# A change to a kernel

A Trainium2 kernel in Tile. Each change is traced through the code before it is run; then its result is given, and at the end why.

## The inputs

From the reference program:

~~~python
D_MODEL = 1024
BATCH = 1
SEQ = 1024
DEPTH = 2
CHUNK = 64
LEFT_CHUNKS = 8
BAND_CHUNKS = LEFT_CHUNKS + 1
BAND = BAND_CHUNKS * CHUNK
HEAD_DIM = 64
MIX_WIDTH = D_MODEL
RWKV_WIDTH = MIX_WIDTH // 2
ATT_WIDTH = MIX_WIDTH - RWKV_WIDTH
RWKV_HEADS = RWKV_WIDTH // HEAD_DIM
ATT_HEADS = ATT_WIDTH // HEAD_DIM
DECAY_LORA = 64
AAA_LORA = 64
GATE_LORA = 128
RWKV_COLS = 3 * RWKV_WIDTH + DECAY_LORA + AAA_LORA + GATE_LORA
IN_COLS = RWKV_COLS + 3 * ATT_WIDTH
MAX_REL = 2 * CHUNK
CONV_WIDTH = 31
D_FF = 4 * D_MODEL
NORM_EPS = 1e-6
LN_EPS = 1e-5
GN_EPS = 64e-5
kernel_name = "rwkv7_chunkattn_conformer_hybrid"
_drawn_inputs = setup_inputs
def setup_inputs(seed: int = 0) -> dict:
    key = jax.random.key(seed)
    ks = jax.random.split(key, 40)
    nrm = lambda i, shape, scale: jax.random.normal(ks[i], shape, jnp.float32) * scale
    gain = lambda i, n: 1.0 + 0.05 * jax.random.normal(ks[i], (n,), jnp.float32)
    return {
        "x": nrm(0, (BATCH, SEQ, D_MODEL), 1.0),
        "l0_norm_mix": gain(1, D_MODEL),
        "l0_w_in": nrm(2, (D_MODEL, IN_COLS), D_MODEL ** -0.5),
        "l0_shift_mu": jax.random.uniform(ks[3], (RWKV_COLS,), jnp.float32),
        "l0_w0": jax.random.uniform(ks[4], (RWKV_WIDTH,), jnp.float32, -6.0, 1.0),
        "l0_w2": nrm(5, (DECAY_LORA, RWKV_WIDTH), DECAY_LORA ** -0.5),
        "l0_a0": nrm(6, (RWKV_WIDTH,), 0.1),
        "l0_a2": nrm(7, (AAA_LORA, RWKV_WIDTH), AAA_LORA ** -0.5),
        "l0_g2": nrm(8, (GATE_LORA, RWKV_WIDTH), GATE_LORA ** -0.5),
        "l0_k_k": 0.85 + nrm(9, (RWKV_WIDTH,), 0.05),
        "l0_k_a": 1.0 + nrm(10, (RWKV_WIDTH,), 0.05),
        "l0_r_k": nrm(11, (RWKV_WIDTH,), 0.1),
        "l0_lnx_w": gain(12, RWKV_WIDTH),
        "l0_lnx_b": nrm(13, (RWKV_WIDTH,), 0.02),
        "l0_rel_bias": nrm(14, (ATT_HEADS, 2 * MAX_REL + 1), 0.5),
        "l0_w_out": nrm(15, (MIX_WIDTH, D_MODEL), MIX_WIDTH ** -0.5),
        "l0_norm_ffn": gain(16, D_MODEL),
        "l0_ffn_up": nrm(17, (D_MODEL, D_FF), D_MODEL ** -0.5),
        "l0_ffn_down": nrm(18, (D_FF, D_MODEL), D_FF ** -0.5),
        "l1_norm_mix": gain(19, D_MODEL),
        "l1_pw1": nrm(20, (D_MODEL, 2 * D_MODEL), D_MODEL ** -0.5),
        "l1_pw1_b": nrm(21, (2 * D_MODEL,), 0.02),
        "l1_dw": nrm(22, (CONV_WIDTH, D_MODEL), CONV_WIDTH ** -0.5),
        "l1_dw_b": nrm(23, (D_MODEL,), 0.02),
        "l1_ln_w": gain(24, D_MODEL),
        "l1_ln_b": nrm(25, (D_MODEL,), 0.02),
        "l1_pw2": nrm(26, (D_MODEL, D_MODEL), D_MODEL ** -0.5),
        "l1_pw2_b": nrm(27, (D_MODEL,), 0.02),
        "l1_norm_ffn": gain(28, D_MODEL),
        "l1_ffn_up": nrm(29, (D_MODEL, D_FF), D_MODEL ** -0.5),
        "l1_ffn_down": nrm(30, (D_FF, D_MODEL), D_FF ** -0.5),
        "final_norm": gain(31, D_MODEL),
    }
def setup_inputs(seed=0):
    import zlib
    import numpy as np
    out = dict(_drawn_inputs(seed))
    spreads = {}
    factors = {'l0_a0': 3.435,
     'l0_k_k': 2.949,
     'l0_lnx_w': 2.683,
     'l0_lnx_b': 6.647,
     'l1_norm_mix': 8.028,
     'l1_pw1_b': 18.493,
     'l1_dw_b': 15.161,
     'l1_ln_b': 7.519,
     'l1_pw2_b': 5.18,
     'l1_ln_w': 3.009}
    for name, (base, spread) in spreads.items():
        noise = np.random.default_rng([zlib.crc32(name.encode()), seed]).standard_normal(out[name].shape)
        drawn = base * np.exp(spread * noise) if base else spread * noise
        out[name] = __import__('jax').numpy.asarray(drawn.astype(out[name].dtype))
    for name, factor in factors.items():
        out[name] = (out[name] * factor).astype(out[name].dtype)
    return out
~~~

## The kernel

This version passes the check below. Parts that the changes do not touch are left out, as marked.

~~~python
import math
from contextlib import ExitStack, contextmanager, nullcontext
import concourse.bass as bass
import concourse.tile as tile
from concourse import mybir
from concourse._compat import with_exitstack
F32 = mybir.dt.float32
F32R = mybir.dt.float32r
AF = mybir.ActivationFunctionType
ALU = mybir.AluOpType
AX = mybir.AxisListType
P = 128
D = 1024
SEQ = 1024
T = 512
KT = 8
KH = 4
C = 64
RT = 256
NCH = RT // C
RW = 512
DFF = 4096
TAPS = 31
EXTW = 767
KEYS = 640
RING = 768
RWKV_TILES = 14
Q0, K0, V0 = 14, 18, 22
VECS = [
# ... lines 30 to 33 left out
VOFF = {}
# ... lines 35 to 38 left out
NVEC = _o
CONSTS = [("ident", 128), ("bones", 128), ("mask", 128), ("xinit", 128), ("scan1", NCH * (C + 1))]
COFF = {}
# ... lines 42 to 45 left out
NCONST = _o
LINE = 32
RUN = 6, 12, 6
def whole(n):
    return -(-n // LINE) * LINE
@with_exitstack
def encoder_trunk(ctx: ExitStack, tc: tile.TileContext, x, vecs, consts, ext, w2a2, g2, w_in, w_out,
                  up0, dn0, pw1, pw2, up1, dn1, out):
    nc = tc.nc
    PS = bass.MemoryType.PSUM
    cpool = ctx.enter_context(tc.tile_pool(name="cpool", bufs=1))
    xpool = ctx.enter_context(tc.tile_pool(name="xpool", bufs=8))
    spool = ctx.enter_context(tc.tile_pool(name="spool", bufs=8))
    wpool = ctx.enter_context(tc.tile_pool(name="wpool", bufs=2))
    dpool = ctx.enter_context(tc.tile_pool(name="dpool", bufs=2))
    tiny = ctx.enter_context(tc.tile_pool(name="tiny", bufs=1))
    dram = ctx.enter_context(tc.tile_pool(name="dram", bufs=1, space=bass.MemoryType.DRAM))
# ... lines 63 to 67 left out
    def psum(tag):
        return ps[tag].tile([P, T], F32, tag=tag, name=tag)
    @contextmanager
    def banks(**counts):
        with ExitStack() as st:
            for tag, n in counts.items():
                ps[tag] = st.enter_context(tc.tile_pool(name="ps_" + tag, bufs=n, space=PS, reuse_waits="tile"))
            yield
    cst = cpool.tile([P, whole(NCONST)], F32, tag="cst", name="cst")
    nc.scalar.dma_start(cst[:, 0:P], consts[:, 0:P])
    nc.scalar.dma_start(cst[:, P:NCONST], consts[:, P:])
    vec = cpool.tile([P, whole(VOFF["dw"])], F32, tag="vec", name="vec")
    nc.scalar.dma_start(vec[:, 0 : VOFF["dw"]], vecs[:, 0 : VOFF["dw"]])
    def con(name, lo=0, n=None):
        n = dict(CONSTS)[name] if n is None else n
        return cst[:, COFF[name] + lo : COFF[name] + lo + n]
    def v(name, j):
        return vec[:, VOFF[name] + j : VOFF[name] + j + 1]
    ident, bones = con("ident"), con("bones")
    ones = cpool.tile([P, P], F32, tag="ones", name="ones")
    nc.gpsimd.memset(ones[:], 1.0)
    small = cpool.tile([P, LINE], F32, tag="small", name="small")
# ... lines 90 to 96 left out
    OMM = VOFF["dw"]
# ... lines 98 to 102 left out
    offd = cpool.tile([P, 4, 16], F32, tag="offd", name="offd")
# ... lines 104 to 107 left out
    cent = cpool.tile([P, C], F32, tag="cent", name="cent")
    nc.vector.tensor_tensor(out=cent[:], in0=ident[:, 0:C], in1=ident[:, C:P], op=ALU.add)
    nc.vector.tensor_scalar(cent[:], cent[:], -1.0 / C, None, op0=ALU.add)
    sfin = cpool.tile([P, 4, C], F32, tag="sfin", name="sfin")
    nc.gpsimd.memset(sfin[:], 0.0)
    pd = [dram.tile([P, SEQ], F32, tag=f"pd{i}", name=f"pd{i}") for i in range(Q0)]
    vd = dram.tile([SEQ, RW], F32, tag="vd", name="vd")
    ph = {i: dram.tile([P, SEQ], F32, tag=f"ph{i}", name=f"ph{i}") for i in range(Q0, V0)}
    pl = {i: dram.tile([P, SEQ], F32, tag=f"pl{i}", name=f"pl{i}") for i in range(Q0, V0)}
    yd = [dram.tile([P, SEQ], F32, tag=f"yd{i}", name=f"yd{i}") for i in range(KT)]
    xd = [[dram.tile([P, T], F32, tag=f"xd{h}_{i}", name=f"xd{h}_{i}") for i in range(KT)] for h in range(2)]
    level = {"run": 10, "support": 1_000_000, "mixer": 2_000_000, "attn": 3_000_000, "dense": 4_000_000}
    class At:
        def __init__(self, name):
            self.name = name
        def __enter__(self):
            self.save = tc.cur_priority
            tc.cur_priority = level[self.name]
        def __exit__(self, *a):
            level[self.name] = tc.cur_priority
            tc.cur_priority = self.save
    runs = {"n": 0, "size": 1, "head": None}
    def dense(*a, **k):
        lead = runs["n"] % runs["size"] == 0
        with At("dense" if lead else "run"):
            ins = nc.tensor.matmul(*a, **k)
        if lead:
            runs["head"] = ins
        else:
            tc.add_manual_dep(ins.ins, runs["head"].ins.name,
                              mybir.DependencyInfo(mybir.DependencyClass.NoSync, mybir.DependencyReason.DATA),
                              reason="dense steps in runs")
        runs["n"] += 1
    class Visit:
        def __init__(self, ready=None):
            self.last, self.ready = None, ready
        def __call__(self, issue, *a, **k):
            with At("run") if self.last is not None else nullcontext():
                ins = issue(*a, **k)
            if self.last is None and self.ready is not None:
                tc.add_manual_dep(ins.ins, self.ready.ins.name,
                                  mybir.DependencyInfo(mybir.DependencyClass.Sync, mybir.DependencyReason.DATA),
                                  reason="a visit begins when its last bank is free")
            if self.last is not None:
                tc.add_manual_dep(ins.ins, self.last.ins.name,
                                  mybir.DependencyInfo(mybir.DependencyClass.NoSync, mybir.DependencyReason.DATA),
                                  reason="one visit to an array shape")
            self.last = ins
    def run_of(n):
        runs.update(n=0, size=n)
    def boost():
        return At("support")
    def tmp(tag="t1"):
        return dpool.tile([P, T], F32, tag=tag, name=tag)
    def split(src, k, scale=None):
        pool = extra[0] if extra[0] is not None and k < 2 else spool
        hi = pool.tile([P, T], F32R, tag="xh", name="xh")
        lo = pool.tile([P, T], F32R, tag="xl", name="xl")
        if scale is None:
            nc.scalar.copy(hi[:], src)
            nc.vector.tensor_tensor(out=lo[:], in0=src, in1=hi[:].bitcast(F32), op=ALU.subtract)
        else:
            nc.scalar.activation(hi[:], src, AF.Copy, scale=scale)
            nc.vector.scalar_tensor_tensor(out=lo[:], in0=src, scalar=scale, in1=hi[:].bitcast(F32),
                                           op0=ALU.mult, op1=ALU.subtract)
        return hi, lo
    ALL = slice(0, T)
    class Stat:
        def __init__(self, pool=None, pre="", ps=None):
            self.acc, self.pool, self.pre, self.ps, self.r = None, pool or dpool, pre, ps or "d", None
        def add(self, src, cols=ALL):
            if self.acc is None:
                self.acc = self.pool.tile([P, T], F32, tag=self.pre + "acc", name="acc", bufs=1)
                nc.scalar.activation(self.acc[:], src, AF.Square)
            else:
                sq = self.pool.tile([P, T], F32, tag=self.pre + "t2", name="t2")
                nc.scalar.activation(sq[:, cols], src[:, cols], AF.Square)
                nc.vector.tensor_tensor(out=self.acc[:, cols], in0=self.acc[:, cols], in1=sq[:, cols], op=ALU.add)
        def sums(self, eps_col=0):
            q = psum("o" if wide[0] and self.ps == "d" else self.ps)
            with At("dense") if wide[0] else nullcontext():
                for j in range(4):
                    nc.tensor.matmul(q[:, j : j + 1], self.acc[:, j * P : (j + 1) * P], ones[:, 0:1], start=True, stop=True)
            c = tiny.tile([P, 4], F32, tag="rc", name="rc", bufs=4)
            nc.vector.tensor_scalar(c[:], q[:, 0:4], 1.0 / D, kc[:, eps_col : eps_col + 1], op0=ALU.mult, op1=ALU.add)
            nc.vector.reciprocal(out=c[:], in_=c[:])
            nc.scalar.activation(c[:], c[:], AF.Sqrt)
            self.part = q, c
        def spread(self):
            q, c = self.part
            with At("dense") if wide[0] else nullcontext():
                for j in range(4):
                    nc.tensor.transpose(q[:, j * P : (j + 1) * P], c[:, j : j + 1].to_broadcast([P, P]), ident)
            self.r = self.pool.tile([P, T], F32, tag=self.pre + "rstd", name="rstd", bufs=1)
            nc.scalar.copy(self.r[:], q[:])
        def rstd(self, eps_col=0):
            if self.r is None:
                self.sums(eps_col)
                self.spread()
            return self.r
    def weight_part(src, n):
        raw = wpool.tile([P, KH, P], F32, tag="wr", name="wr", bufs=4)
        nc.sync.dma_start(raw[:].rearrange("p a b -> p (a b)").rearrange("p (k n) -> p k n", n=n),
                          src.rearrange("(k p) n -> p k n", p=P))
        hi = wb[0].tile([P, KH, P], F32R, tag="wh", name="wh")
        lo = wb[0].tile([P, KH, P], F32R, tag="wl", name="wl")
        nc.scalar.copy(hi[:], raw[:])
        nc.vector.tensor_tensor(out=lo[:], in0=raw[:], in1=hi[:].bitcast(F32), op=ALU.subtract)
        return hi, lo
    def weights(w, row0, m):
        return [weight_part(w[row0 + k0 * P : row0 + (k0 + KH) * P, P * m : P * m + P], P) for k0 in range(0, KT, KH)]
    SPARE = ["d", "d", "a", "a"]
    def gemm(w, row0, mts, rhs, evac, st=None, first=(), taper=False, after=None, halves=False):
        mts = list(mts)
        step = 2 if wide[0] else 1
# ... lines 223 to 226 left out
        if taper:
            cuts = (slice(0, T // 2), slice(T // 2, T)) if halves else (ALL,)
            units[-1:] = [([m], c) for c in cuts for m in units[-1][0]]
        held, late_m, loaded = [], [], {}
        def tail():
            with boost():
                for m, c in late_m:
                    after(m, c)
            late_m.clear()
        def flush():
            with boost():
                for m, c, q in held:
                    evac(m, q, c)
            held.clear()
        def get(m):
            if m not in loaded:
                loaded[m] = weights(w, row0, m)
            return loaded[m]
        for i, (grp, cols) in enumerate(units):
            with boost():
                ws = [first[i]] if i < len(first) else [get(m) for m in grp]
            qs = [psum(SPARE[i] if first and i < len(SPARE) else "d") for _ in grp]
            for k in range(KT):
                if i == 1 and k == 6 and late is not None:
# ... lines 251 to 274 left out
    IN_ORDER = [12, 13] + [t for j in range(4) for t in (j, 4 + j, 8 + j)] + list(range(14, 22))
    def load_x(h, xrp, out=None):
        raws = [xrp.tile([P, KT * P], F32, tag="xr", name="xr", bufs=4) for _ in range(4)]
        def fetch(lo, hi):
            for t in range(4):
                nc.sync.dma_start(raws[t][:, lo:hi], x[h * T + t * P : h * T + (t + 1) * P, lo:hi])
# ... lines 281 to 291 left out
        for k in range(KT):
            q = psum("w" if k % 2 else "a") if h == 0 else psum("w")
            for t in range(4):
                nc.tensor.transpose(q[:, t * P : (t + 1) * P], raws[t][:, k * P : (k + 1) * P], ident)
            if h == 0:
                rhs.append(split(q[:], k, v("g0", k)))
                xt = xpool.tile([P, T], F32, tag="x", name="x")
                if k % 2:
                    nc.vector.tensor_copy(xt[:], q[:])
                else:
                    nc.scalar.copy(xt[:], q[:])
                xs.append(xt)
            else:
                xt = xrp.tile([P, T], F32, tag="xo", name="xo", bufs=2)
                nc.scalar.copy(xt[:], q[:])
                nc.sync.dma_start(xd[1][k][:], xt[:])
                st.add(xt[:])
# ... lines 309 to 311 left out
    def reload_x(h, lp):
        rhs = []
        with boost():
            for k in range(KT):
                xt = lp.tile([P, T], F32, tag="xo", name="xo", bufs=4)
                nc.sync.dma_start(xt[:], xd[h][k][:])
                rhs.append(split(xt[:], k, v("g0", k)))
        return rhs
    def w_in_gemm(h, rhs, st, first=()):
        def evac(m, q, cols):
# ... lines 322 to 326 left out
            else:
                nc.vector.tensor_tensor(out=s[:], in0=q[:], in1=rstd[:], op=ALU.mult)
            ts = slice(h * T, (h + 1) * T)
            if Q0 <= m < V0:
                hi = tmp("t2")
                nc.scalar.copy(hi[:].bitcast(F32R), s[:])
                nc.vector.tensor_tensor(out=s[:].bitcast(F32R), in0=s[:], in1=hi[:], op=ALU.subtract)
                nc.gpsimd.dma_start(ph[m][:, ts], hi[:])
# ... lines 335 to 339 left out
        run_of(RUN[2])
        qs = [psum(tag) for tag in SPARE]
        for k in range(KT):
            with boost():
# ... lines 344 to 346 left out
            for t, q in enumerate(qs):
                ts = slice(t * P, (t + 1) * P)
                dense(q[:], xh[:, ts], hi, start=(k == 0), stop=False)
                dense(q[:], xl[:, ts], hi, start=False, stop=False)
# ... lines 351 to 356 left out
    def rwkv(h, rp, nbuf):
        keep = {}
        for n, w in (("xdt", C), ("wx", C + 1)):
            t = rp.tile([P, whole(NCH * w)], F32, tag=n, name=n)
            t = keep[n] = t[:, 0 : NCH * w].rearrange("p (c t) -> p c t", t=w)
            nc.gpsimd.memset(t, 0.0)
        for i in range(2):
            t = keep["xt", i] = rp.tile([P, NCH, 2, C], F32, tag=f"xt{i}", name=f"xt{i}")
# ... lines 365 to 383 left out
    def rwkv_block(tb, rp, nbuf, keep):
        t0 = tb * RT
        lora_in = {}
        def e(tag="e", bufs=6):
            return rp.tile([P, RT], F32, tag=tag, name=tag, bufs=bufs)
        def load_p(ct):
            t = rp.tile([P, whole(RT + 1)], F32, tag="pt", name="pt", bufs=2)
            if tb == 0:
                nc.gpsimd.memset(t[:, 0:1], 0.0)
                nc.sync.dma_start(t[:, 1 : RT + 1], pd[ct][:, 0:RT])
            else:
                nc.sync.dma_start(t[:, 0 : RT + 1], pd[ct][:, t0 - 1 : t0 + RT])
            return t
        def mix(ct, dst):
            t = load_p(ct)
            d = e()
            nc.scalar.activation(d[:], t[:, 1 : RT + 1], AF.Copy, scale=vec[:, OMM + ct : OMM + ct + 1])
            nc.vector.scalar_tensor_tensor(out=dst, in0=t[:, 0:RT], scalar=v("mu", ct), in1=d[:],
                                           op0=ALU.mult, op1=ALU.add)
        def bank():
            return psum("w")
        def rbank():
            return bank()[:, 0:RT]
        def vbank():
            return psum("v")[:, 0:RT]
        def cbank():
            return psum("c")
        def head_sums(q, src):
            for b in range(RT // P):
                nc.tensor.matmul(q[:, 2 * b : 2 * b + 2], src[:, b * P : (b + 1) * P], bones[:, 0 : C + 1 : C],
                                 start=True, stop=True)
            return tiny.tile([P, 4], F32, tag="hs", name="hs", bufs=3)
        def head_spread(q, r, wide):
            nc.scalar.copy(wide[:].rearrange("p (h c) -> p h c", c=C), r[:].unsqueeze(2).to_broadcast([P, 4, C]))
            for b in range(RT // P):
                nc.tensor.transpose(q[:, b * P : (b + 1) * P], wide[:, b * P : (b + 1) * P], ident)
        def shared():
# ... lines 421 to 423 left out
            sg = rp.tile([P, RT], F32, tag="sg", name="sg", bufs=2)
# ... lines 425 to 428 left out
            for i, s in enumerate((slice(0, C), slice(C, P))):
                o = slice(C - C * i, P - C * i)
                st = lora_in[i] = rp.tile([P, RT], F32R, tag=f"xl{i}", name=f"xl{i}", bufs=1)
                nc.scalar.copy(st[s, :], xwa[s, :])
                nc.vector.tensor_tensor(out=st[o, :], in0=xwa[s, :], in1=st[s, :].bitcast(F32), op=ALU.subtract)
        def prep(hp, u):
            if not lora_in:
                shared()
                yield
            wx = keep["wx"]
            cs = slice(P * hp, P * hp + P)
            r, k = e(), e()
            mix(hp, r[:])
            mix(4 + hp, k[:])
            vp = rp.tile([P, RT], F32, tag="vp", name="vp", bufs=nbuf - 1)
            mix(8 + hp, vp[:])
            yield
            wps = rbank()
            aps = rbank()
            for i, q in enumerate((wps, aps)):
                nc.tensor.matmul(q, lora[i][:, cs], lora_in[i][:], start=True, stop=False)
                nc.tensor.matmul(q, lora[2 + i][:, cs], lora_in[i][:], start=False, stop=True)
            d3 = lambda a: a.rearrange("p (c t) -> p c t", t=C)
            tw = e()
# ... lines 453 to 456 left out
            dx = rp.tile([P, whole(NCH * (C + 1))], F32, tag="dx", name="dx", bufs=1)
            dx = dx[:, 0 : NCH * (C + 1)].rearrange("p (c t) -> p c t", t=C + 1)
            nc.vector.tensor_tensor_scan(dx.rearrange("p c t -> p (c t)"), wx.rearrange("p c t -> p (c t)"),
                                         con("scan1"), 0.0, ALU.mult, ALU.add)
            dinv = e()
            nc.vector.reciprocal(out=d3(dinv[:]), in_=dx[:, :, 1 : C + 1])
            dc = tiny.tile([P, NCH], F32, tag="dc", name="dc", bufs=3)
            nc.gpsimd.tensor_copy(dc[:], dx[:, :, C])
            yield
            ksq = e()
            nc.scalar.activation(ksq[:], k[:], AF.Square, scale=v("k_k", hp))
            sps = rbank()
            inv = head_sums(sps, ksq)
            nc.scalar.activation(inv[:], sps[:, 0:4], AF.Sqrt)
            nc.vector.tensor_scalar(inv[:], inv[:], 1e-12, None, op0=ALU.max)
            nc.vector.reciprocal(out=inv[:], in_=inv[:])
            yield
            head_spread(sps, inv, e())
            yield
            kkn = e()
            nc.vector.scalar_tensor_tensor(out=kkn[:], in0=k[:], scalar=v("k_k", hp), in1=sps,
                                           op0=ALU.mult, op1=ALU.mult)
            ar = rp.tile([P, NCH, 2 * C], F32, tag="ar", name="ar", bufs=nbuf)
# ... lines 480 to 484 left out
            bk = rp.tile([P, NCH, 2 * C], F32, tag="bk", name="bk", bufs=nbuf - 1)
            for lo, off in ((0, 0), (64, C)):
                s = slice(lo, lo + 64)
                nc.vector.scalar_tensor_tensor(out=bk[s, :, off : off + C], in0=d3(aa[s, :]), scalar=0.5,
                                               in1=d3(kkn[s, :]), op0=ALU.mult, op1=ALU.mult)
            nc.scalar.activation(ta[:], ta[:], AF.Identity, bias=half[:, 12 + hp : 13 + hp],
# ... lines 491 to 493 left out
            for lo, off in ((0, C), (64, 0)):
                s = slice(lo, lo + 64)
                nc.vector.tensor_tensor(out=bk[s, :, off : off + C], in0=d3(kp[s, :]), in1=d3(dinv[s, :]), op=ALU.mult)
            yield
            bon = e()
            nc.vector.scalar_tensor_tensor(out=bon[:], in0=r[:], scalar=v("r_k", hp), in1=kp[:],
                                           op0=ALU.mult, op1=ALU.mult)
            bps = rbank()
            nc.tensor.matmul(bps, bones, bon[:], start=True, stop=True)
            bv = rp.tile([P, RT], F32, tag="bv", name="bv", bufs=nbuf)
            freed = nc.vector.tensor_tensor(out=bv[:], in0=bps, in1=vp[:], op=ALU.mult)
            yield
            g = rp.tile([P, NCH, 2, 2, C], F32, tag="g", name="g", bufs=nbuf)
            mask = con("mask").rearrange("p (k t) -> p k t", k=2).unsqueeze(1).to_broadcast([P, 4, 2, C])
            for q4 in range(NCH // 4):
                mb = [bank(), bank()]
                visit = Visit(freed)
                for j in range(4):
                    c = 4 * q4 + j
                    for hd in range(2):
                        s = slice(64 * hd, 64 * hd + 64)
                        visit(nc.tensor.matmul, mb[hd][:, j * P : (j + 1) * P], bk[s, c, :], ar[s, c, :],
                              start=True, stop=True)
                for hd in range(2):
                    nc.vector.tensor_tensor(out=g[:, 4 * q4 : 4 * q4 + 4, :, hd, :],
                                            in0=mb[hd][:].rearrange("p (j k t) -> p j k t", k=2, t=C),
                                            in1=mask, op=ALU.mult)
            msc = dram.tile([2, 16, 16, 16], F32, tag=f"msc{tb}{hp}", name="msc")
# ... lines 522 to 526 left out
            nb = rp.tile([P, 16 * 16], F32, tag="nb", name="nb", bufs=nbuf - 1)
            m0 = msc[:]
            for hd in range(2):
                nc.sync.dma_start(nb[C * hd : C * hd + C, :],
                                  bass.AP(tensor=m0.tensor, offset=m0.offset + 4096 * hd,
                                          ap=[[0, 4], [256, 16], [1, 256]]))
            u.update(hp=hp, g=g, ar=ar, bk=bk, vp=vp, dc=dc, bv=bv, nb=nb)
        def invert(u):
            hp, g, nb = u["hp"], u["g"], u["nb"]
            xi = rp.tile([P, 4, 16], F32, tag="xi", name="xi", bufs=1)
            x0 = con("xinit").rearrange("p (a b) -> p a b", b=32)
            nc.vector.tensor_tensor(out=xi[:], in0=x0[:, :, 0:16], in1=x0[:, :, 16:32], op=ALU.add)
            pairs = nb[:].rearrange("p (s r two) -> p r two s", two=2, r=8)
            fold = rp.tile([P, 8, 16], F32, tag="pr", name="fold", bufs=1)
            nc.vector.tensor_tensor(out=fold[:], in0=pairs[:, :, 0, :],
                                    in1=nb[:, 1 : 1 + 34 * 7 + 1 : 34].unsqueeze(2).to_broadcast([P, 8, 16]),
                                    op=ALU.mult)
            nc.vector.tensor_tensor(out=pairs[:, :, 1, :], in0=pairs[:, :, 1, :], in1=fold[:], op=ALU.add)
            nc.vector.memset(nb[:, 0 : 16 * 16 : 17], 1.0)
            for r in range(8):
                n = 2 * r + 2
                pr = rp.tile([P, 2, 4, 16], F32, tag="pr", name="pr", bufs=1)
                nc.vector.tensor_tensor(out=pr[:, :, :, 0:n],
                                        in0=pairs[:, r, :, 0:n].unsqueeze(2).to_broadcast([P, 2, 4, n]),
                                        in1=xi[:, :, 0:n].unsqueeze(1).to_broadcast([P, 2, 4, n]), op=ALU.mult)
                nc.vector.tensor_reduce(out=xi[:, :, n - 2 : n].rearrange("p j r -> p r j"), in_=pr[:, :, :, 0:n],
                                        op=ALU.add, axis=AX.X)
                if r == 4:
                    yield
            xsc = dram.tile([2, 16, 16, 16], F32, tag=f"xsc{tb}{hp}", name="xsc")
            x0 = xsc[:]
            for hd in range(2):
                nc.sync.dma_start(bass.AP(tensor=x0.tensor, offset=x0.offset + 4096 * hd,
                                          ap=[[64, 4], [256, 16], [1, 64]]),
                                  xi[C * hd : C * hd + C, :, :].rearrange("p a b -> p (a b)"))
            xd16 = keep["xdt"]
            for hd in range(2):
                for b in range(4):
                    p0 = 64 * hd + 16 * b
                    nc.sync.dma_start(xd16[p0 : p0 + 16, :, 16 * b : 16 * b + 16],
                                      xsc[hd, 4 * b : 4 * b + 4, :, :].rearrange("i j r -> j i r"))
            xn = e("e2", 2)
            nc.vector.transpose(out=xn[:], in_=xd16.rearrange("p c t -> p (c t)"))
            blk = lambda a: a.rearrange("p (c t) -> p c t", t=C)
            hs = [slice(0, C), slice(C, P)]
            tq = vbank()
            for c in range(NCH):
                for hd, s in enumerate(hs):
                    nc.tensor.matmul(tq[s, c * C : c * C + C], g[s, c, 0, hd, :], xn[s, c * C : c * C + C],
                                     start=True, stop=True)
            yield
            at = rp.tile([P, RT], F32, tag="at", name="at", bufs=1)
            nc.vector.tensor_tensor(out=blk(at[:]), in0=blk(tq),
                                    in1=offd[:].rearrange("p a b -> p (a b)").unsqueeze(1).to_broadcast([P, NCH, C]),
                                    op=ALU.mult)
            rhs = xd16
            for i in range(3):
                uq = vbank()
                for c in range(NCH):
                    for s in hs:
                        nc.tensor.matmul(uq[s, c * C : c * C + C], at[s, c * C : c * C + C], rhs[s, c, :],
                                         start=True, stop=True)
                yield
                if i < 2:
                    rhs = blk(e("e2", 2)[:])
                    nc.vector.tensor_tensor(out=rhs, in0=blk(uq), in1=xd16, op=ALU.add)
            xt = u["xt"] = keep["xt", hp % 2]
            for hd, s in enumerate(hs):
                nc.vector.tensor_tensor(out=xt[s, :, hd, :], in0=blk(uq)[s, :, :], in1=xd16[s, :, :], op=ALU.add)
        def stacks(u):
            bk, vp = u["bk"], u["vp"]
            bkt = rp.tile([P, NCH, 2, C], F32, tag="bkt", name="bkt", bufs=nbuf - 1)
            vs = rp.tile([P, 2, 2, NCH, C], F32, tag="vs", name="vs", bufs=nbuf - 1)
            u.update(bkt=bkt, vs=vs)
            tp = psum("v")
            for c in range(NCH):
                nc.tensor.transpose(tp[:, c * P : (c + 1) * P], bk[:, c, :], ident)
            nc.scalar.copy(bkt[:].rearrange("p c h t -> p (c h t)"), tp[:])
            yield
            tp = vbank()
            halves = ((0, slice(0, C), slice(C, P)), (1, slice(C, P), slice(0, C)))
            for c in range(NCH):
                for hd, s, o in halves:
                    nc.tensor.matmul(tp[o, c * C : c * C + C], vp[s, c * C : c * C + C], cent[s, :], start=True, stop=True)
            for hd, s, o in halves:
                nc.scalar.copy(vs[o, :, hd, :, :].rearrange("p k c t -> p k (c t)"),
                               tp[o, :].unsqueeze(1).to_broadcast([C, 2, RT]))
            yield
        def late(u):
            g, ar, hp = u["g"], u["ar"], u["hp"]
            for hd in range(2):
                s = slice(64 * hd, 64 * hd + 64)
                nc.scalar.copy(g[s, :, 0, hd, :], ar[s, :, 0:C])
        def chain(u):
            hp, g, ar, dc, bkt, vs, xt = (u[n] for n in ("hp", "g", "ar", "dc", "bkt", "vs", "xt"))
            uv, sv = vs[:, 0, :, :, :], vs[:, 1, :, :, :]
            hs = [slice(0, 64), slice(64, 128)]
            for hd in range(2):
                nc.vector.tensor_copy(sv[hs[hd], hd, 0, :], sfin[hs[hd], hp, :])
            cb = cbank()
            zp, up, sp = cb[:, 0:P], cb[:, 0:C], cb[:, P : 2 * P]
            own = [slice(0, C), slice(C, P)]
            for c in range(NCH):
                nc.tensor.matmul(zp, g[:, c, 0, :, :].rearrange("p h t -> p (h t)"), sv[:, :, c, :], start=True, stop=True)
                zs = rp.tile([P, C], F32, tag="zs", name="zs", bufs=2)
                nc.vector.tensor_copy(zs[hs[0], :], zp[hs[0], own[0]])
                nc.scalar.copy(zs[hs[1], :], zp[hs[1], own[1]])
                nc.tensor.matmul(up, xt[:, c, :, :].rearrange("p h t -> p (h t)"), zs[:], start=True, stop=True)
                nc.vector.tensor_copy(uv[hs[0], 0, c, :], up[hs[0], :])
                nc.scalar.copy(uv[hs[1], 1, c, :], up[hs[1], :])
                sd = rp.tile([P, C], F32, tag="sd", name="sd", bufs=1)
                for hd in range(2):
                    nc.scalar.activation(sd[hs[hd], :], sv[hs[hd], hd, c, :], AF.Copy, scale=dc[hs[hd], c : c + 1])
                nc.tensor.matmul(sp, bkt[:, c, :, :].rearrange("p h t -> p (h t)"), uv[:, :, c, :], start=True, stop=True)
                for hd in range(2):
                    dst = sv[hs[hd], hd, c + 1, :] if c + 1 < NCH else sfin[hs[hd], hp, :]
                    nc.vector.scalar_tensor_tensor(out=dst, in0=sp[hs[hd], own[hd]], scalar=dc[hs[hd], c : c + 1],
                                                   in1=sd[hs[hd], :], op0=ALU.mult, op1=ALU.add)
                yield
            yp = cb[:, RT : 2 * RT]
            chunks = [(c, slice(c * C, c * C + C)) for c in range(NCH)]
            for c, cc in chunks:
                for hd in range(2):
                    nc.tensor.matmul(yp[hs[hd], cc], sv[hs[hd], hd, c, :], ar[hs[hd], c, C : 2 * C],
                                     start=(c == 0), stop=False)
            for c, cc in chunks:
                for hd in range(2):
                    nc.tensor.matmul(yp[hs[hd], cc], uv[:, hd, c, :], g[:, c, 1, hd, :],
                                     start=False, stop=(c == NCH - 1))
            y = e("e3", 2)
            nc.scalar.copy(y[:], yp)
            yield
            u["y"] = y
        def finish(u):
            hp, yc, bv = u["hp"], u["y"], u["bv"]
            sq = e("e3", 2)
            nc.scalar.activation(sq[:], yc[:], AF.Square)
            vq = vbank()
            rs = head_sums(vq, sq)
            nc.scalar.activation(rs[:], vq[:, 0:4], AF.Sqrt, bias=kc[:, 2:3], scale=1.0 / C)
            nc.vector.reciprocal(out=rs[:], in_=rs[:])
            yield
            head_spread(vq, rs, e("e3", 2))
            nc.vector.scalar_tensor_tensor(out=yc[:], in0=yc[:], scalar=v("lnx_w", hp), in1=vq,
                                           op0=ALU.mult, op1=ALU.mult)
            nc.vector.scalar_tensor_tensor(out=yc[:], in0=yc[:], scalar=v("lnx_b", hp), in1=bv[:],
                                           op0=ALU.add, op1=ALU.add)
            gp = vbank()
            nc.tensor.matmul(gp, g2s[:, P * hp : P * hp + P], lora_in["sg"][:], start=True, stop=True)
            nc.vector.tensor_tensor(out=yc[:], in0=yc[:], in1=gp, op=ALU.mult)
            nc.gpsimd.dma_start(yd[hp][:, t0 : t0 + RT], yc[:])
        def stage2(u):
            yield from stacks(u)
            yield from invert(u)
            late(u)
        def stage3(u):
            yield from chain(u)
            yield from finish(u)
        out = []
        for hp in range(4):
# ... lines 687 to 689 left out
    def attention(h, ap):
        ql = ap.tile([P, 2, P], F32, tag="ql", name="ql")
        nc.gpsimd.memset(ql[C:P, 0, :], 0.0)
        nc.gpsimd.memset(ql[0:C, 1, :], 0.0)
        for hp in range(4):
            kk = ap.tile([P, 2, RING], F32, tag="kk", name="kk", bufs=1)
            heads = lambda a: a.rearrange("(hd p) t -> p hd t", p=C)
            def load_keys(j, n):
                at = slice(j * P % RING, j * P % RING + n * P)
                src = slice(j * P, (j + n) * P)
                for hd, s in enumerate((slice(0, C), slice(C, P))):
                    o = slice(C - C * hd, P - C * hd)
                    nc.sync.dma_start(kk[s, hd, at], ph[K0 + hp][s, src])
                    nc.sync.dma_start(kk[o, hd, at], pl[K0 + hp][s, src])
            vts = {}
            def keys(j):
                vt = ap.tile([P, P], F32, tag="vt", name="vt", bufs=6)
                nc.sync.dma_start(vt[:], vd[j * P : (j + 1) * P, hp * P : (hp + 1) * P])
                vts[j] = vt
            bias = []
            for hd in range(2):
                b = ap.tile([P, KEYS], F32, tag=f"bias{hd}", name=f"bias{hd}")
# ... lines 712 to 717 left out
            for qi in range(4):
                p = 4 * h + qi
                k0 = max(0, p - 4)
                qq = ap.tile([P, 2, P], F32, tag="qq", name="qq", bufs=2)
                for half_ in (slice(0, C), slice(C, P)):
                    nc.sync.dma_start(qq[half_, :, :], heads(ph[Q0 + hp][:, p * P : (p + 1) * P]))
                for hd, s in enumerate((slice(0, C), slice(C, P))):
                    nc.sync.dma_start(ql[s, hd, :], pl[Q0 + hp][s, p * P : (p + 1) * P])
                new = [j for j in range(k0, p + 1) if j not in vts]
# ... lines 727 to 736 left out
                for hd in range(2):
                    pt = ap.tile([P, KEYS], F32, tag="pt", name="pt", bufs=3)
                    st = tiny.tile([P, 8], F32, tag="st", name="st", bufs=4)
                    for i, (lo, hi) in enumerate(cuts):
                        sb = psum("a")
                        at = (k0 * P + lo) % RING
                        ks = slice(at, at + hi - lo)
                        nc.tensor.matmul(sb[:, 0 : hi - lo], qq[:, hd, :].bitcast(F32R), kk[:, hd, ks].bitcast(F32R),
                                         start=True, stop=False)
                        nc.tensor.matmul(sb[:, 0 : hi - lo], ql[:, hd, :].bitcast(F32R), kk[:, hd, ks].bitcast(F32R),
                                         start=False, stop=True)
                        nc.vector.tensor_tensor_reduce(out=pt[:, lo:hi], in0=sb[:, 0 : hi - lo],
                                                       in1=bias[hd][:, b0 + lo : b0 + hi],
# ... lines 750 to 759 left out
                for hd in range(2):
                    pT = ap.tile([P, KEYS], F32, tag="pt", name="pT", bufs=3)
                    for j0 in range(0, nkt, 4):
                        q = psum("a")
                        n = min(4, nkt - j0)
                        for j in range(n):
                            nc.tensor.transpose(q[:, j * P : (j + 1) * P], pr[hd][:, (j0 + j) * P : (j0 + j + 1) * P], ident)
                        nc.scalar.copy(pT[:, j0 * P : (j0 + n) * P], q[:, 0 : n * P])
                    pts.append(pT)
                ob = psum("a")
                visit = Visit()
                for j in reversed(range(nkt)):
                    for hd in (1, 0):
                        cs = slice(hd * C, hd * C + C)
                        visit(nc.tensor.matmul, ob[cs, 0:P], vts[k0 + j][:, cs], pts[hd][:, j * P : (j + 1) * P],
                              start=(j == nkt - 1), stop=(j == 0))
                yo = ap.tile([P, P], F32, tag="yo", name="yo", bufs=1)
                nc.vector.tensor_copy(yo[:], ob[:, 0:P])
                nc.gpsimd.dma_start(yd[4 + hp][:, p * P : (p + 1) * P], yo[:])
    def fetch_x(h):
        xs = []
        for k in range(KT):
            t = xpool.tile([P, T], F32, tag="x", name="x")
            nc.sync.dma_start(t[:], xd[h][k][:])
            xs.append(t)
        return xs
    def stash_x(h, xs):
        for k in range(KT):
            nc.gpsimd.dma_start(xd[h][k][:], xs[k][:])
    def residual_gemm(w, row0, rhs, xs, bias=None, last=None, taper=False, after=None, halves=False):
        def evac(m, q, cols):
            if bias is None:
                nc.vector.tensor_tensor(out=xs[m][:, cols], in0=q[:, cols], in1=xs[m][:, cols], op=ALU.add)
            else:
                nc.vector.scalar_tensor_tensor(out=xs[m][:], in0=q[:], scalar=v(bias, m), in1=xs[m][:],
                                               op0=ALU.add, op1=ALU.add)
            if last is not None:
                last(m, cols)
        gemm(w, row0, range(KT), rhs, evac, taper=taper, after=after, halves=halves)
    def norm_collect(xs, gname):
        st = Stat()
        rhs = [None] * KT
        def last(m, cols):
            if gname is not None:
                rhs[m] = split(xs[m][:], m, v(gname, m))
            st.add(xs[m][:], cols)
        return st, rhs, last
    def mixer_out(h, xs, mp):
        with boost():
            rhs = []
            for k in range(KT):
                t = mp.tile([P, T], F32, tag="mh", name="mh")
                nc.sync.dma_start(t[:], yd[k][:, h * T : (h + 1) * T])
                rhs.append(split(t[:], k))
        st, nrhs, last = norm_collect(xs, "g1")
        residual_gemm(w_out, 0, rhs, xs, last=last)
        return nrhs, st
    def ffn(xs, rhs, rst, up, dn, mp, nxt, out_to=None, late=None):
# ... lines 818 to 823 left out
        def evac(m, q, cols):
            rstd = rst.rstd()
            t = tmp("t1")
            nc.vector.scalar_tensor_tensor(out=t[:], in0=q[:], scalar=0.0, in1=rstd[:], op0=ALU.max, op1=ALU.mult)
            sq = tmp("t2")
            nc.scalar.activation(sq[:], t[:], AF.Square)
            hi = mp.tile([P, T], F32R, tag="mh", name="mh")
            nc.scalar.activation(hi[:], t[:], AF.Square)
            lo = mp.tile([P, T], F32R, tag="ml", name="ml")
            nc.vector.tensor_tensor(out=lo[:], in0=sq[:], in1=hi[:].bitcast(F32), op=ALU.subtract)
            mids[m // KT][m % KT] = (hi, lo)
        done = 0
        for grp in range(groups):
# ... lines 837 to 843 left out
            residual_gemm(dn, grp * D, mids[grp], xs, last=last if end else None, taper=end and nxt is None,
                          after=out_to.add if end and out_to is not None else None,
                          halves=out_to is not None and out_to.final)
        return nrhs, st
    def glu(h, rhs, st, up):
        us = [None] * KT
        hold = {}
        def evac(m, q, cols):
# ... lines 852 to 856 left out
            else:
# ... lines 858 to 861 left out
                u = up.tile([P, T + TAPS - 1], F32, tag="u", name="u", bufs=8)
# ... lines 863 to 870 left out
    def conv(us, up):
        cs = []
        acc = up.tile([P, T], F32, tag="cmean", name="cmean", bufs=1)
        for j in range(KT):
            c = up.tile([P, T], F32, tag="cv", name="cv", bufs=8)
# ... lines 876 to 881 left out
            if j == 0:
                nc.scalar.copy(acc[:], c[:])
            else:
                nc.vector.tensor_tensor(out=acc[:], in0=acc[:], in1=c[:], op=ALU.add)
            cs.append(c)
        return cs, acc
    def conv_norm(cs, acc, up):
        mp = psum("w")
        with At("dense"):
            nc.tensor.matmul(mp[:], ones[:], acc[:], start=True, stop=True)
        st = Stat(up, "c", "w")
        for j in range(KT):
# ... lines 894 to 901 left out
    def pw2_block(cs, xs):
        with boost():
            rhs = [split(cs[k][:], k) for k in range(KT)]
        st, nrhs, last = norm_collect(xs, "g3")
        residual_gemm(pw2, 0, rhs, xs, bias="pw2_b", last=last)
        return nrhs, st
    class Out:
        def __init__(self, h, xs, op, final):
            self.h, self.xs, self.op, self.final, self.st = h, xs, op, final, None
            self.o = [None] * 8
            self.r = tiny.tile([P, 4], F32, tag="orst", name="orst", bufs=2)
        def add(self, m, cols):
            n = tmp("t1")
            nc.scalar.activation(n[:, cols], self.xs[m][:, cols], AF.Copy, scale=v("gf", m))
            q = psum("o")
            c2, j = divmod(m, 4)
            ts = range(cols.start // P, cols.stop // P)
# ... lines 919 to 921 left out
            for t in ts:
                if self.o[4 * c2 + t] is None:
                    self.o[4 * c2 + t] = self.op.tile([P, T + TAPS - 1], F32, tag="u", name="u", bufs=8)
# ... lines 925 to 927 left out
                else:
                    nc.scalar.copy(dst, src)
            if self.final and m == KT - 1:
                self.write(ts)
        def finish(self):
            with boost():
                self.write(range(4))
        def write(self, ts):
            q = psum("o")
            for t in ts:
                with At("dense"):
                    nc.tensor.matmul(q[:, t : t + 1], self.st.acc[:, t * P : (t + 1) * P], ones[:, 0:1], start=True, stop=True)
            w = slice(ts[0], ts[-1] + 1)
            r = self.r
            nc.scalar.activation(r[:, w], q[:, w], AF.Sqrt, bias=kc[:, 0:1], scale=1.0 / D)
            nc.vector.reciprocal(out=r[:, w], in_=r[:, w])
            for c2 in range(2):
                for t in ts:
                    rows = slice(self.h * T + t * P, self.h * T + (t + 1) * P)
                    o = self.o[4 * c2 + t][:, 0:T]
                    if t % 2:
# ... lines 949 to 952 left out
    with banks(d=2, w=2, v=1, c=1, a=2), tc.tile_pool(name="lop", bufs=1) as lop, tc.tile_pool(name="wp1", bufs=4) as wb[0]:
        lora = [lop.tile([P, RW], F32R, tag=f"lora{i}", name=f"lora{i}") for i in range(4)]
        for i in range(2):
            nc.gpsimd.memset(lora[2 + i][C - C * i : P - C * i, :].bitcast(F32), 0.0)
        g2s = lop.tile([P, RW], F32, tag="g2s", name="g2s")
        nc.scalar.dma_start(g2s[:], g2)
        bs = ExitStack()
        bp = bs.enter_context(tc.tile_pool(name="bp", bufs=1, reuse_waits="tile"))
        with tc.tile_pool(name="xrp", bufs=4, reuse_waits="tile") as xrp:
            with boost():
                xa, ra, sa, first = load_x(0, xrp)
                for i, s in enumerate((slice(0, C), slice(C, P))):
                    raw = xrp.tile([P, RW], F32, tag=f"lr{i}", name="lr", bufs=1)
                    for half_ in (slice(0, C), slice(C, P)):
                        nc.scalar.dma_start(raw[half_, :], w2a2[s, :])
                    nc.scalar.copy(lora[i][:], raw[:])
                    nc.vector.tensor_tensor(out=lora[2 + i][s, :], in0=raw[s, :], in1=lora[i][s, :].bitcast(F32), op=ALU.subtract)
            w_in_gemm(0, ra, sa, first)
# ... lines 971 to 973 left out
            es = xrp.tile([8, KT * P], F32, tag="xr", name="es", bufs=4)
            nc.sync.dma_start(es[:, 0:EXTW], ext)
            rows = dram.tile([8, EXTW], F32, tag="rows", name="rows")
            nc.sync.dma_start(rows[:], es[:, 0:EXTW])
            extd = []
            for i in range(8):
                t = dram.tile([P, EXTW + 1], F32, tag=f"ext{i}", name=f"ext{i}")
# ... lines 981 to 983 left out
        with ExitStack() as es:
            rp, ap, lp = (es.enter_context(tc.tile_pool(name=n, bufs=1, reuse_waits="tile")) for n in ("rp", "ap", "lp"))
# ... lines 986 to 991 left out
        with tc.tile_pool(name="mp", bufs=8, reuse_waits="tile") as mp, tc.tile_pool(name="rp2", bufs=1, reuse_waits="tile") as rp, tc.tile_pool(name="ap2", bufs=1, reuse_waits="tile") as ap:
# ... lines 993 to 999 left out
            stash_x(0, xa)
    wide[0] = True
    run_of(1)
    with banks(d=5, w=1, o=2), tc.tile_pool(name="wp2", bufs=8, reuse_waits="tile") as wb[0], tc.tile_pool(name="mp2", bufs=10, reuse_waits="tile") as mp, tc.tile_pool(name="sx", bufs=4, reuse_waits="tile") as extra[0], tc.tile_pool(name="up", bufs=1, reuse_waits="tile") as up:
        dwt = up.tile([P, KT * TAPS], F32, tag="dwt", name="dwt")
        nc.scalar.dma_start(dwt[:], vecs[:, VOFF["dw"] : NVEC])
        halo = up.tile([P, KT, TAPS - 1], F32, tag="halo", name="halo")
# ... lines 1007 to 1026 left out
        r, s = pw2_block(cb, xb)
        ffn(xb, r, s, up1, dn1, mp, None, Out(1, xb, up, True))
        deferred.pop()()
_INS = ["x", "vecs", "consts", "ext", "w2a2", "g2", "w_in", "w_out", "up0", "dn0", "pw1", "pw2", "up1", "dn1"]
_OUTS = [((1024, 1024), "float32")]
# ... lines 1032 to 1067 left out
def kernel(**inputs):
# ... lines 1069 to 1076 left out
    for name in _INS:
        a = _np.ascontiguousarray(data[name])
        arrays[f"in_{name}_dram"] = a
        args.append(nc.dram_tensor(f"in_{name}_dram", a.shape, _mybir.dt.from_np(a.dtype), kind="ExternalInput").ap())
    for i, (shape, dtype) in enumerate(_OUTS):
        dt = _mybir.dt.from_np(_np.dtype(dtype))
        args.append(nc.dram_tensor(f"out_{i}_dram", shape, dt, kind="ExternalOutput").ap())
# ... lines 1084 to 1088 left out
~~~

## The check

Each version is built for the chip and then run in the instruction-level simulator with its race detector on. The run must end, and the outputs must be finite and agree with the reference within bounds. A version can fail by a data race, a semaphore race, a deadlock, NaN or inf, wrong values, a read of memory that it has not written, or a refusal by the build. The simulator fills memory that was never written with NaN and refuses most reads of bytes that still belong to an earlier tile. Tile gives a tile its slot at its first write; tiles of one tag take their slots in the order in which the code first writes them, while other ready work may be reordered; a deadlock over slots is found when the kernel is built.

## Change 1, to the kernel above

~~~diff
--- before.py
+++ after.py
@@ -569,16 +569,26 @@
             nc.vector.transpose(out=xn[:], in_=xd16.rearrange("p c t -> p (c t)"))
             blk = lambda a: a.rearrange("p (c t) -> p c t", t=C)
             hs = [slice(0, C), slice(C, P)]
-            tq = vbank()
+            pair = psum("v")
+            tq, tv = pair[:, 0:RT], pair[:, RT : 2 * RT]
+            visit = Visit()
             for c in range(NCH):
                 for hd, s in enumerate(hs):
-                    nc.tensor.matmul(tq[s, c * C : c * C + C], g[s, c, 0, hd, :], xn[s, c * C : c * C + C],
-                                     start=True, stop=True)
+                    visit(nc.tensor.matmul, tq[s, c * C : c * C + C], g[s, c, 0, hd, :], xn[s, c * C : c * C + C],
+                          start=True, stop=True)
+            vp, vs = u["vp"], u["vs"]
+            for c in range(NCH):
+                for s, o in (hs, hs[::-1]):
+                    visit(nc.tensor.matmul, tv[o, c * C : c * C + C], vp[s, c * C : c * C + C], cent[s, :],
+                          start=True, stop=True)
             yield
             at = rp.tile([P, RT], F32, tag="at", name="at", bufs=1)
             nc.vector.tensor_tensor(out=blk(at[:]), in0=blk(tq),
                                     in1=offd[:].rearrange("p a b -> p (a b)").unsqueeze(1).to_broadcast([P, NCH, C]),
                                     op=ALU.mult)
+            for hd, o in ((0, hs[1]), (1, hs[0])):
+                nc.scalar.copy(vs[o, :, hd, :, :].rearrange("p k c t -> p k (c t)"),
+                               tv[o, :].unsqueeze(1).to_broadcast([C, 2, RT]))
             rhs = xd16
             for i in range(3):
                 uq = vbank()
@@ -594,7 +604,7 @@
             for hd, s in enumerate(hs):
                 nc.vector.tensor_tensor(out=xt[s, :, hd, :], in0=blk(uq)[s, :, :], in1=xd16[s, :, :], op=ALU.add)
         def stacks(u):
-            bk, vp = u["bk"], u["vp"]
+            bk = u["bk"]
             bkt = rp.tile([P, NCH, 2, C], F32, tag="bkt", name="bkt", bufs=nbuf - 1)
             vs = rp.tile([P, 2, 2, NCH, C], F32, tag="vs", name="vs", bufs=nbuf - 1)
             u.update(bkt=bkt, vs=vs)
@@ -602,15 +612,6 @@
             for c in range(NCH):
                 nc.tensor.transpose(tp[:, c * P : (c + 1) * P], bk[:, c, :], ident)
             nc.scalar.copy(bkt[:].rearrange("p c h t -> p (c h t)"), tp[:])
-            yield
-            tp = vbank()
-            halves = ((0, slice(0, C), slice(C, P)), (1, slice(C, P), slice(0, C)))
-            for c in range(NCH):
-                for hd, s, o in halves:
-                    nc.tensor.matmul(tp[o, c * C : c * C + C], vp[s, c * C : c * C + C], cent[s, :], start=True, stop=True)
-            for hd, s, o in halves:
-                nc.scalar.copy(vs[o, :, hd, :, :].rearrange("p k c t -> p k (c t)"),
-                               tp[o, :].unsqueeze(1).to_broadcast([C, 2, RT]))
             yield
         def late(u):
             g, ar, hp = u["g"], u["ar"], u["hp"]
~~~

### Trace

**1. The hunks.**
- Hunk 1 (`invert`): `tq = vbank()` becomes `pair = psum("v")`, with `tq` on columns 0:256 and `tv` on columns 256:512. The eight `tq` matmuls go through a `Visit`, and eight `vp`×`cent` matmuls into `tv` join the same visit. Two ScalarE copies `tv` → `vs` are added after the VectorE `at` instruction. It touches pool `ps_v` and tags `vp`, `vs`, `at`, `cent`.
- Hunk 2 (`stacks`): `vp` is no longer unpacked.
- Hunk 3 (`stacks`): one `yield`, one `vbank()` tile, eight matmuls and two copies are removed.

**2. Geometry.** `psum` gives `[P, T]` fp32, 512 × 4 = 2048 bytes per partition, which is one bank. With `banks(... v=1 ...)` the tag has one slot. `tq` is bytes 0–1023 and `tv` is bytes 1024–2047 of that one bank. No PSUM or SBUF space is added. With RT = 256 and C = 64, NCH = 4.

**3. The `tq` loop by hand.** The row tile follows the start partition of the operands, and the column tile follows the start partition of the output.
- c=0, hd=0: operands on partitions 0–63 (row tile 0), output on partitions 0–63, bank columns 0–63.
- c=0, hd=1: operands on 64–127 (row tile 64), output on 64–127, columns 0–63.
- c=3, hd=1 (last, matmul 8): row tile 64, output on partitions 64–127 (quadrants 2, 3), columns 192–255.

In this loop each quadrant has a single row tile writing it: row tile 0 writes quadrants 0 and 1, row tile 64 writes quadrants 2 and 3.

**4. The `tv` loop by hand.** `(hs, hs[::-1])` unpacks as (s=0:64, o=64:128), then (s=64:128, o=0:64).
- c=0, first (matmul 9): `vp[0:64, 0:64]`, `cent[0:64, :]`, row tile 0, output on partitions 64–127 (quadrants 2, 3), columns 256–319.
- c=0, second (matmul 10): row tile 64, output on partitions 0–63 (quadrants 0, 1), columns 256–319.
- c=2: the same pairing, columns 384–447.
- c=3, second (matmul 16): row tile 64, partitions 0–63, columns 448–511.

In this loop the pairing is crossed: row tile 0 writes quadrants 2 and 3, row tile 64 writes quadrants 0 and 1.

**5. Do two row tiles now write one bank × quadrant with nothing between them?** Matmul 8 (row tile 64, quadrants 2, 3) is followed directly by matmul 9 (row tile 0, quadrants 2, 3) in the same bank. Matmul 7 (row tile 0, quadrants 0, 1) and matmul 10 (row tile 64, quadrants 0, 1) form a second such pair.

The Trainium skill, "PSUM — Partial Sum Buffer", states that different row tiles may not access one bank at the same time and that software must synchronise them. It measures two TensorE writes from different row tiles of one tiling mode into one bank × quadrant as a collision, with an error at four or more fp32 columns. These matmuls write 64 columns. It also says a different address in the same bank × quadrant still collides, so the disjoint column ranges give no protection.

**6. Does anything order matmul 8 before matmul 9?**
- `Visit()` is built with `ready=None`, so the `DependencyClass.Sync` edge is never added.
- Each later call adds only `DependencyClass.NoSync` on `self.last`, which fixes queue order and adds no semaphore wait.
- The Trainium skill, "TensorE: Matmul & The Clock Gate", states that matmuls start and end in program order, but that those on different row groups run concurrently, starting about 4 ns apart. Queue order therefore does not separate the two writes in time.
- The columns are disjoint (192–255 against 256–319), so the two write no byte in common. Tile's same-bank serialisation within a tile covers pairs on two different engines, and two TensorE instructions get queue order only.
- Matmul 9 waits for `vp`, written in `prep`, and for `cent`, written at kernel start. Neither wait involves matmul 8's completion.

The pair is unordered in every call of `invert`, and the visit chain makes them neighbours in the queue.

**7. The wait that went with the removed block.** Before the change the crossed matmuls had their own tile, `tp = vbank()`. The next tile of tag `v`, `tq`, could take the single slot only after `tp` was released, that is after the ScalarE copies out of `tp`. Those copies wait on the matmuls' completion, so a semaphore chain separated the crossed writes from the straight ones. That chain disappears once both loops share `pair`.

**8. Does the unchanged `yp` code contradict step 5?** `sv[hs[hd], ...]` has 64 rows, and each quadrant of `yp` is written by its own row tile. The following `uv[:, hd, c, :]` spans all 128 rows, so it overlaps both earlier row groups and writes the same bytes. That is not two disjoint row tiles of one tiling mode. In `prep`, where each head's matmul writes all 128 partitions, `mb = [bank(), bank()]` gives each row tile its own bank. Neither place has the pattern of step 5.

**9. Written-bits.** Every matmul into `pair` has `start=True, stop=True`. Each clears the bits over bank × its quadrants, leaves other data alone, and overwrites its own columns. Nothing accumulates in `pair`, so matmuls 9–16 leave the `tq` data intact for `blk(tq)`.

**10. Readers of `pair`.** VectorE reads `tq` for `at`, and ScalarE reads `tv[o, :]`. These are two engines on one bank within one tile, which Tile serialises, against each other and against the TensorE writes. The VectorE instruction has one PSUM input and `offd` from SBUF, which is legal. The next tile, `uq = vbank()`, waits for the release of `pair`, after both readers. Those readers need only `pair`, `offd` and the slots of `at` and `vs`, none of which depends on `uq`.

**11. Who writes `vs` before it is read?** `stage2` runs `stacks` first, so `u["vs"]` exists when `invert` fetches it, and `u["vp"]` is set at the end of `prep`.
- New mapping: hd=0 → o=64:128, hd=1 → o=0:64. `tv[64:128]` comes from s=0:64, which is head 0.
- Old `halves`: (0, 0:64, 64:128) and (1, 64:128, 0:64). The mapping is identical.
- `chain` then writes `sv[hs[hd], hd, 0, :]` before the `zp` matmul reads `sv[:, :, 0, :]`, and the crossed halves come from the copies, which are traced in `stage2` before `stage3`.

The values are unchanged by the move.

**12. Slots of `vp` and `vs`.** `vp` (`bufs=nbuf - 1`) now lives until matmul 16 of `invert`, so the next unit's `mix(8 + hp, vp[:])` may wait longer. The first write of `vs` comes later, which shortens its life, but it now happens while `pair` is held, and it waits for the previous unit's `chain`. That `chain` uses `cbank()` and not tag `v`. The value of `nbuf` and the interleaving of the stages, now one `yield` shorter, lie in left-out lines, so a slot cycle is neither shown nor excluded there.

**13. Weighing.** Shapes, values, written-bits, first writes and space all close. A slot deadlock at build is possible only through unseen lines, and the printed lines show no cycle. The row-tile conflict of steps 5–7 follows from the printed lines on every schedule: matmuls 8 and 9, from row tiles 64 and 0, write quadrants 2 and 3 of one bank with only a `NoSync` edge between them. The forecast is a PSUM bank conflict reported as a data race at the first `invert`.

Verdict before the run: it fails with a data race (chance of passing: 14 in 100).

### Result

The version failed with a data race.

~~~text
PsumBankConflict: PSUM bank conflict (core 0): PE WRITE(v_1771) and the earlier PE WRITE(v_1771) both use PSUM bank 4, partitions 64-95, and nothing orders them: the earlier instruction is PE instruction #554 and engine PE is only synchronized with PE instructions through #532. PSUM collision: two Tensor Engine matmuls from different row tiles (stationary operands at SBUF partitions 64 and 0, tiling mode 64x64) write the same PSUM bank quadrant (partitions 64-127 and 64-127) without ordering. The PE array runs different row tiles of one tiling mode concurrently; on trn2 this is NRT error 1004 (PSUM_COLLISION) at 4 or more fp32 columns per matmul and silently wrong sums at 1-2 columns.
Prior Instruction I-1779 :  PE Matmult out=[dt.float32@v_1771_set+32960:[[512, 64], [1, 64]]] in=[dt.float32@e2_1769_set+16576:[[256, 64], [1, 64]], dt.float32@g_1657_set+66368:[[1024, 64], [1, 64]]] start_tensor_calc=True stop_tensor_calc=True tile_size=(64, 64) tile_position=(64, 64)  update:S[PE_49]++1
Current Instruction I-1780 :  PE Matmult out=[dt.float32@v_1771_set+33024:[[512, 64], [1, 64]]] in=[dt.float32@cent_95_set:[[64, 64], [1, 64]], dt.float32@vp_1599_set:[[256, 64], [1, 64]]] start_tensor_calc=True stop_tensor_calc=True tile_size=(64, 64) tile_position=(0, 64) 
~~~

## Trying a fix

Step 5 found it: the message's I-1779 and I-1780 are its matmuls 8 and 9, row tiles 64 and 0, both on partitions 64–127 of bank 4. A repair must give each quadrant one row tile; straight `tv` matmuls, with heads crossed in the copies, keep the single visit.

~~~diff
--- before.py
+++ after.py
@@ -579,6 +579,6 @@
             vp, vs = u["vp"], u["vs"]
             for c in range(NCH):
-                for s, o in (hs, hs[::-1]):
-                    visit(nc.tensor.matmul, tv[o, c * C : c * C + C], vp[s, c * C : c * C + C], cent[s, :],
+                for s in hs:
+                    visit(nc.tensor.matmul, tv[s, c * C : c * C + C], vp[s, c * C : c * C + C], cent[s, :],
                           start=True, stop=True)
             yield
@@ -587,7 +587,7 @@
                                     in1=offd[:].rearrange("p a b -> p (a b)").unsqueeze(1).to_broadcast([P, NCH, C]),
                                     op=ALU.mult)
-            for hd, o in ((0, hs[1]), (1, hs[0])):
+            for hd, (s, o) in enumerate((hs, hs[::-1])):
                 nc.scalar.copy(vs[o, :, hd, :, :].rearrange("p k c t -> p k (c t)"),
-                               tv[o, :].unsqueeze(1).to_broadcast([C, 2, RT]))
+                               tv[s, :].unsqueeze(1).to_broadcast([C, 2, RT]))
             rhs = xd16
             for i in range(3):
~~~

Row tile 0 now writes only partitions 0–63 of `pair` and row tile 64 only 64–127, through all sixteen matmuls. Head 0 still reaches `vs[64:128]`, head 1 `vs[0:64]`, so values stay. No tile or byte is added. The new risk is a ScalarE copy between partition halves; `shared` shows such a shift only on VectorE. A later fault may have been hidden, since the run stopped at the first conflict, but the build had found no slot deadlock. Chance of passing: 86 in 100.

The patched version passed the check.

The run confirms that the fault is gone and that the ScalarE copies between partition halves give right values; the patched version was not run on a chip. The patch cures the fault: each quadrant of `pair` has one row tile. It keeps the single visit and adds no wait, giving up only the crossed outputs. "A repair must give each quadrant one row tile" is too strong: a semaphore wait between the groups is another cure.

## Why change 1 failed

The rule that decides the case comes from the Trainium skill, "PSUM — Partial Sum Buffer": two TensorE writes from different row tiles of one tiling mode must not be in one bank × quadrant at once. At 64 columns such an overlap raises error 1004, so by that rule a run on a chip can be hit too. Before the change the crossed matmuls had their own tile of tag `v`, and with `v=1` the slot passed on only after the copies out of it.

The trace in hindsight. Steps 5 and 6 decided it, with the columns and row tiles of steps 3 and 4. Step 6's "makes them neighbours in the queue" claims more than the code gives: `Visit` adds a queue order and the "run" priority, and the message does not show the two as adjacent in the queue. Step 7 named the lost wait; "The next tile of tag `v`, `tq`" there and "The next tile, `uq = vbank()`" in step 10 rest on the left-out interleaving, and so does "the previous unit's `chain`" in step 12 on the left-out `nbuf`. Step 12's doubt also rested on left-out lines and is settled: the version was built and ran, so no slot deadlock was found. The patched version keeps the moved copies and the head mapping of step 11, though the crossing now happens in the copies; its pass supports that step. In step 13, "at the first `invert`" is likely, but the message does not say so. "On every schedule" went beyond the code: `NoSync` fixes order, not adjacency, and other schedules were not run.

To carry over. When two sets of matmuls that use fewer than 128 rows are merged into one PSUM tile, list the row tile and output quadrants of each matmul. If one quadrant of the bank is written from two row tiles of one tiling mode, look for a wait or an explicit drain between them; disjoint columns and queue order do not supply one.
